# A change to a kernel

A Trainium2 kernel in raw Bass. Each change is traced through the code before it is run; then its result is given, and at the end why.

## The inputs

From the reference program:

~~~python
D_MODEL = 1024
BATCH = 1
SEQ = 256
DEPTH = 2
HEAD_DIM = 64
N_HEADS_GDN = 6
N_HEADS_DSW = 6
N_HEADS_SB = 4
D_GDN = N_HEADS_GDN * HEAD_DIM
D_DSW = N_HEADS_DSW * HEAD_DIM
D_SB = N_HEADS_SB * HEAD_DIM
D_MIX = D_GDN + D_DSW + D_SB
CONV_WIDTH = 4
GDN_CHUNK = 64
DSW_CONFIGS = ((128, 1), (512, 4), (2048, 16))
SB_BLOCK = 128
D_FF = 2816
N_EXPERTS = 8
TOP_K = 2
MOE_D_FF = 3584
PLE_DIM = 256
N_DENSE = (DEPTH + 1) // 2
N_MOE = DEPTH // 2
RMS_EPS = 1e-6
IN_SPLITS = (D_GDN,) * 4 + (N_HEADS_GDN,) * 2 + (D_DSW,) * 3 + (D_SB,) * 3
D_IN = 4 * D_GDN + 2 * N_HEADS_GDN + 3 * D_DSW + 3 * D_SB
kernel_name = 'hybrid_gdn_dilated_stickbreaking_moe'
F32 = jnp.float32
_drawn_inputs = setup_inputs
def setup_inputs(seed: int = 0) -> dict:
    key = jax.random.key(seed)
    ks = jax.random.split(key, 24)
    def nrm(k, shape, scale):
        return scale * jax.random.normal(k, shape, F32)
    dt = jnp.exp(jax.random.uniform(ks[6], (DEPTH, N_HEADS_GDN), F32, math.log(1e-3), math.log(1e-1)))
    return {
        'x': nrm(ks[0], (BATCH, SEQ, D_MODEL), 1.0),
        'p': nrm(ks[1], (DEPTH, BATCH, SEQ, PLE_DIM), 1.0),
        'attn_norm_w': 1.0 + nrm(ks[2], (DEPTH, D_MODEL), 0.02),
        'w_in': nrm(ks[3], (DEPTH, D_MODEL, D_IN), D_MODEL ** -0.5),
        'conv_w': nrm(ks[4], (DEPTH, CONV_WIDTH, 3 * D_GDN), CONV_WIDTH ** -0.5),
        'a_log': jnp.log(jax.random.uniform(ks[5], (DEPTH, N_HEADS_GDN), F32, 1.0, 16.0)),
        'dt_bias': dt + jnp.log(-jnp.expm1(-dt)),
        'gdn_norm_w': 1.0 + nrm(ks[7], (DEPTH, HEAD_DIM), 0.02),
        'dsw_norm_w': 1.0 + nrm(ks[8], (DEPTH, HEAD_DIM), 0.02),
        'sb_norm_w': 1.0 + nrm(ks[9], (DEPTH, HEAD_DIM), 0.02),
        'w_out': nrm(ks[10], (DEPTH, D_MIX, D_MODEL), D_MIX ** -0.5),
        'ffn_norm_w': 1.0 + nrm(ks[11], (DEPTH, D_MODEL), 0.02),
        'ffn_w1': nrm(ks[12], (N_DENSE, D_MODEL, D_FF), D_MODEL ** -0.5),
        'ffn_w3': nrm(ks[13], (N_DENSE, D_MODEL, D_FF), D_MODEL ** -0.5),
        'ffn_w2': nrm(ks[14], (N_DENSE, D_FF, D_MODEL), D_FF ** -0.5),
        'router_w': nrm(ks[15], (N_MOE, D_MODEL, N_EXPERTS), D_MODEL ** -0.5),
        'moe_w1': nrm(ks[16], (N_MOE, N_EXPERTS, D_MODEL, MOE_D_FF), D_MODEL ** -0.5),
        'moe_w3': nrm(ks[17], (N_MOE, N_EXPERTS, D_MODEL, MOE_D_FF), D_MODEL ** -0.5),
        'moe_w2': nrm(ks[18], (N_MOE, N_EXPERTS, MOE_D_FF, D_MODEL), MOE_D_FF ** -0.5),
        'ple_proj': nrm(ks[19], (DEPTH, PLE_DIM, D_MODEL), PLE_DIM ** -0.5),
        'ple_norm_w': 1.0 + nrm(ks[20], (DEPTH, D_MODEL), 0.02),
        'ple_gate': nrm(ks[21], (DEPTH, D_MODEL, D_MODEL), D_MODEL ** -0.5),
        'final_norm_w': 1.0 + nrm(ks[22], (D_MODEL,), 0.02),
    }
def setup_inputs(seed=0):
    import zlib
    import numpy as np
    out = dict(_drawn_inputs(seed))
    spreads = {}
    factors = {'gdn_norm_w': 18.714,
     'dsw_norm_w': 8.245,
     'sb_norm_w': 9.881,
     'ple_norm_w': 200.0,
     'final_norm_w': 22.621,
     'ffn_norm_w': 4.719}
    for name, (base, spread) in spreads.items():
        noise = np.random.default_rng([zlib.crc32(name.encode()), seed]).standard_normal(out[name].shape)
        drawn = base * np.exp(spread * noise) if base else spread * noise
        out[name] = jnp.asarray(drawn.astype(out[name].dtype))
    for name, factor in factors.items():
        out[name] = (out[name] * factor).astype(out[name].dtype)
    return out
~~~

## The kernel

This version passes the check below. Parts that the changes do not touch are left out, as marked.

~~~python
from contextlib import ExitStack
import numpy as np
import concourse.bass as bass
from concourse import mybir
ALU = mybir.AluOpType
ACT = mybir.ActivationFunctionType
F32 = mybir.dt.float32
F32R = mybir.dt.float32r
I32 = mybir.dt.int32
AX_X = mybir.AxisListType.X
P = 128
T, D = 256, 1024
NB = T // P
KC = D // P
DEPTH = 2
HD = 64
HG, HW, HS = 6, 6, 4
DG, DW, DS = HG * HD, HW * HD, HS * HD
CONV = 4
FF = 2816
NF = FF // P
NE, TOPK, MFF = 8, 2, 3584
NJ = MFF // 512
PLE = 256
EPS = 1e-6
SCALE = HD ** -0.5
SLOPES = [2.0 ** (-8.0 * (i + 1.0) / HW) for i in range(HW)]
WINDOWS = ((128, 1), (512, 4), (2048, 16))
FAR = -1e30
MORE = T * TOPK // (P + 1)
NI = NE + MORE + 1
FIRST = 4
RING = 6
LEAD = 4
SLOT = 2048
GS, GW = 4, 384
HEAD_PARTS = ((DG, HW, 0), (0, HG, NB * HW), (DG + DW, HS, NB * (HW + HG)))
OUT_CHUNKS = (3, 4, 5, 0, 1, 2, 6, 7)
OUT_TILES = ((0, 2, 1), (2, 1, 1), (3, 2, 3), (5, 1, 3), (6, 2, 2))
NLEV = 7
SMALL = 4
SIDE = 1 << SMALL
NBLK = P // SIDE
NSYS = NB * HG
NPAIR = NSYS * NBLK
CQ = 9
CA = 10
class Count:
    def __init__(self, sem):
        self.sem, self.k = sem, 0
    def up(self):
        self.k += 1
        return 1
    @property
    def n(self):
        return self.k
class Tiles:
    def __init__(self):
        self.at, self.filled, self.drained, self.last, self.phase = {}, 0, {"v": 0, "a": 0}, {}, "before"
    def add(self, key, bank, who):
        self.filled += 1
        for w in who:
            self.drained[w] += 1
        before = self.last.get(bank)
        self.at[key] = dict(bank=bank, filled=self.filled, before=before, phase=self.phase,
                            back=int(self.phase == "after" and before["phase"] == "round"),
                            drained={w: self.drained[w] for w in who})
        self.last[bank] = self.at[key]
    def drain(self, key, who):
        for w in who:
            self.drained[w] += 1
        self.at[key]["drained"] = {w: self.drained[w] for w in who}
def system_at(k, b):
    n = GW * (2 * (k % 2) + b) + P * (k // 2)
    return slice(n, n + P)
def group_heads(g):
    return [(2 * q + g // 2, g % 2, P * q) for q in range(3)]
def turn_tiles(t, occ, banks):
# ... lines 79 to 86 stand in the diff
    n = GS * (lev - SMALL) + g
    return [(kind, k) for kind, at in ASIDE for k, m in enumerate(at) if m == n]
def mixer_tiles(t, L):
    n = [0]
    def add(key, who):
        t.add(key, n[0] % 8, who)
        n[0] += 1
    turn_tiles(t, 3 * L, [(c, (4, 5, 6, 7)[c]) for c in EARLY + LATE] if L == 0 else [(c, c) for c in LATE])
    for b in range(NB):
        add(("J", L, b, 0), "a")
    add(("RB", L), "a")
    for c in range(3):
        add(("I", L, c), "a")
    add(("G", L), "v")
    for g in range(GS):
        add(("R", L, g), "v")
    for c in (3, 4, 5):
        add(("I", L, c), "a")
    add(("N2", L), "v")
    n[0] += 4
    add(("I", L, 6), "a")
    for g in range(GS):
        add(("KK", L, g), "v")
    add(("I", L, 7), "a")
    for g in range(GS):
        add(("QK", L, g), "v")
    add(("I", L, 8), "a")
    for c in range(2):
        add(("V", L, c), "a")
    add(("V", L, 2), "v")
    add(("I", L, 9), "a")
    for b in range(NB):
        add(("J", L, b, 1), "a")
    for k in range(HW):
        add(("D", L, k), "v")
    for k in range(HS):
        add(("Z", L, k), "a")
    for b in range(NB):
        add(("J", L, b, 2), "a")
    for lev in range(SMALL, NLEV):
        for g in range(GS):
            add(("P", L, lev, g), "a")
            if lev > SMALL:
                add(("Y", L, lev - 1, g), "a")
        for g in range(GS):
            add(("Y" if lev == NLEV - 1 else "X", L, lev, g), "v")
            for kind, k in aside(lev, g):
                if kind in WHO_ASIDE:
                    add((kind, L, k), WHO_ASIDE[kind])
    tail = [0]
    def beside_output(key, who):
        t.add(key, tail[0] % 4, who)
        tail[0] += 1
    for key, who in (("W0", "v"), ("OT", 0), ("OT", 1), ("S", "a"), ("KS0", "v"), ("KS1", "v"), ("U", "a"), ("QS0", "a"),
                     ("QS1", "a"), ("W1", "v"), ("O0", "a"), ("O1", "v"), ("OT", 4), ("OT", 2), ("OT", 3)):
        if key == "OT":
            beside_output((key, L, who), "av")
        else:
            beside_output((key, L), who)
    for m in range(2):
        for b in range(NB):
            t.add(("WO", L, b, m), 4 + 2 * m + b, "v")
        for c in (EARLY, LATE)[m]:
            t.add(("T", 3 * L + 1, c), c, "av")
def ple_tiles(t, L):
    for m in range(2):
        for b in range(NB):
            t.add(("PP", L, b, m), 2 * m + b, "")
        turn_tiles(t, 3 * L + 2, [(c, 4 + c) for c in (EARLY, LATE)[m]])
    for m in range(2):
        for b in range(NB):
            t.add(("PG", L, b, m), 4 + 2 * m + b, "a")
        for b in range(NB):
            t.drain(("PP", L, b, m), "v")
        if L == 0 and m == 0:
            turn_tiles(t, 3, [(c, c) for c in EARLY])
def gather_tiles(t, when):
    t.add(("GA", when, 0), 2, "av")
    t.add(("GA", when, 1), 3, "av")
def round_tiles(t, last):
# ... lines 167 to 212 left out
            tile["before"], tile["back"] = t.last[tile["bank"]], 1
# ... lines 214 to 217 left out
def plan_loads(tiles):
    order, until, turn = [], {}, {}
    early = [0]
    def add(key, tile, signal=False, behind=None):
# ... lines 222 to 228 left out
    for L in range(DEPTH):
# ... lines 230 to 236 left out
        add(("SCRATCH", L), ("CS", L, HS - 1), behind=("J", L, 1, 2))
        for m in range(2):
            add(("WO", L, m, 0), ("WO", L, 1, m), signal=True)
            add(("WO", L, m, 1), ("WO", L, 1, m))
# ... lines 241 to 264 left out
    before, signals = len(order), early[0]
# ... lines 266 to 273 left out
    after = order[before:]
    return dict(before=order[:before], each=each, after=after, last=last, until=until, turn=turn,
                per_signal=per_signal)
# ... lines 277 to 330 left out
def build(nc, x, stream, experts, columns, rows, final_w, consts, out):
# ... lines 332 to 334 left out
    in_round, after = plan["before"] + plan["each"], plan["before"] + plan["after"]
    load_at = {key: n for order in (in_round, after) for n, key in enumerate(order)}
# ... lines 337 to 339 left out
    kept_free = [n for n, key in enumerate(in_round) if key[0] == "SCRATCH"]
    with ExitStack() as ctx:
# ... lines 342 to 375 left out
        m_rows, xt_rows, x_inv_rows = (nc.dram_tensor(n, (NSYS * (P + 1), P), F32, kind="Internal").ap()
                                       for n in ("m_rows", "xt_rows", "x_inv_rows"))
        slots_dram = nc.dram_tensor("slots_dram", (P * NI, 1), I32, kind="Internal").ap()
        sizes = dict(xc=CQ * (T + 3) + 1, qkv=CQ * T, att=CA * T, z=NB * DG, dva=NB * HW * (HD + 1), sva=NB * DS,
                     dec=1536, mt=1536, xt=1536, xi=1536, ab=24, em=30, lnp=12, beta=12, g=12, gc=18, xa=12,
# ... lines 381 to 404 left out
        squares = area("xc", 0, 1536)
        pbuf = area("xc", 0, 1536)
        coupling, small_t, small, outer = (area("xc", 256 * i, 256) for i in range(4))
        vt = area("xc", 1536, NB * DG).rearrange("p (b c) -> p b c", b=NB)
        dec, mt, xt, xi = area("dec"), area("mt"), area("xt"), area("xi")
# ... lines 410 to 451 left out
        over = part(R0 + 20, 8)
# ... lines 453 to 455 left out
        gate = part(R0 + 68, 16).rearrange("p (b e) -> p b e", b=NB)
# ... lines 457 to 476 left out
        rest = part(place["xt"][0], 3 * D)
# ... lines 478 to 515 left out
        s_clear = [sem(f"inverse_rows_zeroed_{n}") for n in range(2)]
        s_mout, s_coupled = sem("couplings_written"), sem("couplings_landed")
        s_sinv = sem("small_inverses_ready")
        s_sout = [sem(f"small_inverses_written_{n}") for n in range(2)]
        s_xin = [sem(f"small_inverses_landed_{n}") for n in range(2)]
# ... lines 521 to 527 left out
        def bank(key, start=0, width=512):
# ... lines 529 to 531 left out
        def filled(eng, key, it=None, back=0):
            eng.wait_ge(s_fill, through(tiles.at[key]["filled"] - back * per_fill, it, per_fill))
        def drained(eng, key, who, it=None, back=0):
            eng.wait_ge(s_free[who], through(tiles.at[key]["drained"][who] - back * per_drain[who], it, per_drain[who]))
        class Split:
            def __init__(self, one):
                self.one, self.next, self.end, self.order = one, 0, n_before + LEAD, in_round
            def in_round(self):
                assert self.next == n_before + LEAD
                self.end = n_before + per_load + LEAD
            def after(self):
                assert self.next == self.end
                self.next, self.end, self.order = n_before + LEAD, len(after), after
            def one_more(self, it):
                if self.next in kept_free:
                    self.next += 1
                self.one(self.next, it)
                self.next += 1
            def ahead(self, count):
                for _ in range(count):
                    self.one_more(None)
            def behind(self, key, it=None, most=RING):
                now = tiles.at[key]["filled"]
                end = min(self.next + most, self.end)
                while self.next < end and (self.next < LEAD or plan["turn"][self.order[self.next - LEAD]] <= now):
                    if self.next in kept_free:
                        self.next += 1
                    else:
                        self.one_more(it)
        def loads_through(n):
            return n + 1 - sum(m <= n for m in kept_free)
        def loads_of_slot(n):
            return n // RING + 1 - sum(m <= n and (n - m) % RING == 0 for m in kept_free)
        def split_upper(n, it):
            nc.scalar.wait_ge(s_land[n % RING], through(16 * loads_of_slot(n), it, 16 * laps))
            nc.scalar.copy(whi[:, n % RING, :], raw[:, n % RING, :]).then_inc(s_hi, 1)
        def split_lower(n, it):
            nc.vector.wait_ge(s_hi, through(loads_through(n), it, per_load))
            nc.vector.tensor_tensor(wlo[:, n % RING, :], raw[:, n % RING, :], whi[:, n % RING, :].bitcast(F32),
                                    ALU.subtract).then_inc(s_lo, 1)
        def ready(eng, key, it=None):
            eng.wait_ge(s_lo, through(loads_through(load_at[key]), it, per_load))
        def upper_ready(eng, key, it=None):
            eng.wait_ge(s_hi, through(loads_through(load_at[key]), it, per_load))
        def weights(key, start, width):
            n = load_at[key] % RING
            return whi[:, n, start:start + width], wlo[:, n, start:start + width]
        def joined(ap, lev, odd):
            w = 1 << lev
            return ap.rearrange("p (c two w) -> p c two w", two=2, w=w)[:, :, odd, :]
        def packed(ap, lev):
            return ap.rearrange("p (c w) -> p c w", w=1 << lev)
        def rows_of_systems(ap):
            return ap.rearrange("(s p) i -> p s i", p=P + 1)[0:P]
        def diagonal_blocks(ap):
            r = (P + 1) * P // NBLK
            flat = ap.rearrange("a i -> (a i)").rearrange("(q r) -> q r", r=r)
            return flat[:, 0:SIDE * P].rearrange("q (j c) -> q j c", c=P)[:, :, 0:SIDE]
        def square(ap):
            return ap[0:NPAIR].rearrange("p (j i) -> p j i", i=SIDE)
        block = ctx.enter_context(nc.Block())
        @block.sync
        def _(sp):
            sp.dma_start(h[:, :, :], x.rearrange("(b p) c -> p b c", p=P)).then_inc(s_in, 16)
            sp.dma_start(cst[:, 0:P], consts[:, 0:P]).then_inc(s_small, 16)
            sp.dma_start(cols[:, :], columns).then_inc(s_small, 16)
            sp.dma_start(rws[:, :], rows).then_inc(s_small, 16)
            def load(src, order, n, it=None):
                if n >= RING:
                    kind, what = plan["until"][order[n - RING]]
                    if kind == "tile":
                        filled(sp, what, it)
                    else:
                        sp.wait_ge(s_used, through(what, it, per_signal))
                sp.dma_start(raw[:, n % RING, :], src).then_inc(s_land[n % RING], 16)
            def expert_slot(e, key):
                return experts[bass.ds(e * per_load + expert_place(key), 1), :, :].rearrange("a p f -> (a p) f")
            def of_round(e, following, it):
                for k in range(RING, per_load + RING):
                    key = plan["each"][k % per_load]
                    of_next = k >= per_load or key[0] in "AB" and key[2] == 0
                    load(expert_slot(following if of_next else e, key), in_round + plan["each"], n_before + k, it)
            def blocks_out_and_in(L):
                drained(sp, ("KK", L, GS - 1), "v")
# ... lines 616 to 631 stand in the diff
                    continue
                load(experts[expert_place(key)] if n >= n_stream else stream[loads_through(n) - 1], in_round, n)
                if n == 2:
# ... lines 635 to 642 stand in the diff
            more = sp.value_load(table[0:1, MORE + 2:MORE + 3], min_val=0, max_val=MORE)
            with sp.If(more > 0):
                with sp.Fori(0, more) as r:
                    e = sp.value_load(table[0:1, bass.ds(r, 1)], min_val=0, max_val=NE - 1)
                    following = sp.value_load(table[0:1, bass.ds(r + 1, 1)], min_val=0, max_val=NE - 1)
                    of_round(e, following, r + NE - 1)
            e = sp.value_load(table[0:1, bass.ds(more, 1)], min_val=0, max_val=NE - 1)
            for k in range(RING, len(plan["after"])):
                key = plan["after"][k]
                load(expert_slot(e, key) if k < plan["last"] else stream[n_stream - DEPTH + k - plan["last"]], after,
                     n_before + k, more + NE - 1)
            filled(sp, ("WO", 1, 1, 1))
            sp.dma_start(finw, final_w).then_inc(s_fw, 16)
            for b in range(NB):
                sp.wait_ge(s_res, b + 1)
                sp.dma_start(out[P * b:P * b + P, :], res[:, b, :]).then_inc(s_out, 16)
            sp.wait_ge(s_out, 16 * NB)
        @block.gpsimd
        def _(pool):
            st = Count(s_pstep)
            def rstd(occ):
                pool.wait_ge(s_sumsq, 2 * NB * (occ + 1))
                nc.gpsimd.tensor_tensor(area("rs", 68, 2), area("rs", 64, 2), area("rs", 66, 2),
                                        ALU.add).then_inc(st.sem, st.up())
                pool.wait_ge(st.sem, st.n)
                nc.gpsimd.tensor_scalar(area("rs", 70, 2), area("rs", 68, 2), 1.0 / D, EPS, ALU.mult,
                                        ALU.add).then_inc(st.sem, st.up())
                pool.wait_ge(st.sem, st.n)
                nc.gpsimd.tensor_tensor(area("rstd", 0, 2), area("rs", 70, 2), area("rs", 32, 2), ALU.pow).then_inc(s_rstd, 1)
            def head_rstd(L):
                _, count, start = HEAD_PARTS[0]
                width = NB * count
                pool.wait_ge(s_oss, 3 * L + 1)
                nc.gpsimd.tensor_scalar(area("ss", 32 + start, width), area("ss", start, width), 1.0 / HD, EPS, ALU.mult,
                                        ALU.add).then_inc(st.sem, st.up())
                pool.wait_ge(st.sem, st.n)
                nc.gpsimd.tensor_tensor(area("rs", start, width), area("ss", 32 + start, width), area("rs", 32, width),
                                        ALU.pow).then_inc(s_ors, 1)
            def small_inverses(L):
                drained(pool, ("N2", L), "v")
                nc.gpsimd.memset(small[0:NPAIR], 0.0).then_inc(st.sem, st.up())
                pool.wait_ge(st.sem, st.n)
                nc.gpsimd.memset(small[0:NPAIR, 0:SIDE * SIDE:SIDE + 1], 1.0).then_inc(st.sem, st.up())
                pool.wait_ge(st.sem, st.n)
                pool.wait_ge(s_coupled, 16 * L + 16)
                m, x, u = square(coupling).rearrange("p j i -> p i j"), square(small), square(outer)
                for a in range(SIDE - 1, 0, -1):
                    shape = [NPAIR, SIDE - a, a]
                    nc.gpsimd.tensor_tensor(u[:, 0:SIDE - a, 0:a], m[:, a:a + 1, 0:a].broadcast_to(shape),
                                            x[:, a:SIDE, a:a + 1].broadcast_to(shape), ALU.mult).then_inc(st.sem, st.up())
                    pool.wait_ge(st.sem, st.n)
                    ins = nc.gpsimd.tensor_tensor(x[:, a:SIDE, 0:a], x[:, a:SIDE, 0:a], u[:, 0:SIDE - a, 0:a],
                                                  ALU.subtract)
                    if a > 1:
                        ins.then_inc(st.sem, st.up())
                        pool.wait_ge(st.sem, st.n)
                    else:
                        ins.then_inc(s_sinv, 1)
                pool.wait_ge(s_sinv, 2 * L + 1)
                nc.gpsimd.tensor_copy(square(small_t), small[0:NPAIR].rearrange("p (j i) -> p i j", i=SIDE)).then_inc(s_sinv, 1)
            def mixers(L):
                rstd(3 * L)
                def scaled_channels(first, end):
                    for t in range(first, end):
                        drained(pool, ("I", L, t), "a")
                        own = [c for c in (2 * t, 2 * t + 1) if c < CQ + CA]
                        for c in own:
                            ins = nc.gpsimd.tensor_tensor(channel(c), channel(c), rrow, ALU.mult)
                        ins.then_inc(s_scaled, 1)
                scaled_channels(0, 3)
                if L == 0:
                    pool.wait_ge(s_cst, 16)
                    nc.gpsimd.memset(part(place["xt"][0], NSYS * (P + 1)), 0.0).then_inc(st.sem, st.up())
                    pool.wait_ge(st.sem, st.n)
                    for rows_out, signal in ((xt_rows, s_clear[0]), (x_inv_rows, s_clear[1])):
                        pool.dma_start(rows_out.rearrange("a i -> (a i)").rearrange("(p c) -> p c", p=P),
                                       part(place["xt"][0], NSYS * (P + 1))).then_inc(signal, 16)
                for g in range(GS):
                    pool.wait_ge(s_dexp, GS * L + g + 1)
                    d = dec[:, GW * g:GW * g + GW].rearrange("p (s i) -> p s i", s=3)
# ... lines 723 to 740 left out
                for lev in range(SMALL, NLEV):
                    for g in range(GS):
# ... lines 743 to 745 left out
                        for kind, k in aside(lev, g):
                            if kind == "scales":
# ... lines 748 to 803 left out
        def residual_ready(eng, occ, b, m, items):
            if occ == 0:
                eng.wait_ge(s_in, 16)
            elif occ in (1, 4):
                drained(eng, ("WO", occ // 3, b, m), "v")
# ... lines 809 to 815 left out
        def _(act):
# ... lines 817 to 850 left out
            def mixers(L):
# ... lines 852 to 857 left out
                    squares_of(0, 1)
                else:
                    squares_of(3, 1)
                    turned_residual(3, LATE)
                split.behind(("T", 3 * L, 3))
                token_major(L, 0)
                act.wait_ge(s_gin, L + 1)
                nc.scalar.activation(area("em"), area("em"), ACT.Exp).then_inc(s_gexp, 1)
                act.wait_ge(s_gadd, L + 1)
                nc.scalar.activation(area("lnp"), area("e1", 0, 12), ACT.Ln).then_inc(s_gln, 1)
                def channels(t):
                    filled(act, ("I", L, t))
                    for c in (2 * t, 2 * t + 1):
                        if c < CQ + CA:
                            ins = nc.scalar.copy(channel(c), bank(("I", L, t), T * (c % 2), T))
                    ins.then_inc(s_free["a"], 1)
                    split.behind(("I", L, t))
                def silu(j):
                    act.wait_ge(s_conv, CQ * L + 3 * j + 3)
                    v = qkv[:, 3 * j:3 * j + 3, :]
                    nc.scalar.activation(v, v, ACT.Silu).then_inc(s_silu, 1)
                filled(act, ("RB", L))
                nc.scalar.copy(rrow, bank(("RB", L), 0, T)).then_inc(s_free["a"], 1)
                channels(0)
                channels(1)
                channels(2)
                silu(0)
                channels(3)
                silu(1)
                act.wait_ge(s_gx, L + 1)
                nc.scalar.activation(area("eg"), area("gx"), ACT.Exp).then_inc(s_eg, 1)
                for g in range(GS):
                    drained(act, ("R", L, g), "v")
                    d = dec[:, GW * g:GW * g + GW]
                    nc.scalar.activation(d, d, ACT.Exp).then_inc(s_dexp, 1)
                channels(4)
                drained(act, ("J", L, 1, 0), "a")
                nc.scalar.activation(area("z"), area("z"), ACT.Silu).then_inc(s_zg, 1)
                channels(5)
                act.wait_ge(s_n2, L + 1)
                nc.scalar.activation(area("nk").rearrange("p (b h) -> p b h", b=NB), key_squares, ACT.Sqrt).then_inc(s_nk, 1)
                channels(6)
                channels(7)
                silu(2)
                channels(8)
                for b in range(NB):
                    filled(act, ("V", L, b))
                    nc.scalar.copy(vt[:, b, :], bank(("V", L, b), 0, DG)).then_inc(s_free["a"], 1)
                channels(9)
                token_major(L, 1)
                def beside(kind, k):
                    if kind == "exp":
                        act.wait_ge(s_nm, 2 * L + k // 3 + 1)
                        for b in range(NB):
                            v = prob(L, k)[:, 0:P] if b == 0 else prob(L, k)[:, P:384]
                            ins = nc.scalar.activation(v, v, ACT.Exp, scale=SCALE, bias=area("nm", HW * b + k, 1))
                        ins.then_inc(s_dex, 1)
                    elif kind == "log1p":
                        for j in range(2):
                            ins = nc.scalar.activation(es_pair(L, j), es_pair(L, j), ACT.Ln, bias=1.0)
                        ins.then_inc(s_zl, 1)
                    elif kind == "CS":
                        grown(k)
                    elif kind == "splits":
                        split.ahead(1)
                def grown(k):
                    drained(act, ("CS", L, k), "v")
                    nc.scalar.activation(zs(k), zs(k), ACT.Exp).then_inc(s_ze, 1)
                def turned_output(c):
                    first, count, _ = OUT_TILES[c]
                    filled(act, ("OT", L, c))
                    nc.scalar.copy(xh[:, T * first:T * first + T * count],
                                   bank(("OT", L, c), 0, T * count)).then_inc(s_free["a"], 1)
                def head_roots(n):
                    _, count, start = HEAD_PARTS[n]
                    roots = area("ss", 32 + start, NB * count)
                    if n == 1:
                        act.wait_ge(s_oss, 3 * L + 3)
                        nc.scalar.activation(roots, roots, ACT.Sqrt).then_inc(s_osr, 1)
                    else:
# ... lines 938 to 947 stand in the diff
                    ins = nc.scalar.activation(es_pair(L, j), es_pair(L, j), ACT.Exp, scale=-1.0)
                ins.then_inc(st.sem, st.up())
                for k in range(3):
                    beside("exp", k)
                token_major(L, 2)
                act.wait_ge(st.sem, st.n)
                for lev in range(SMALL, NLEV):
                    for g in range(GS):
                        at = slice(GW * g, GW * g + GW)
                        filled(act, ("P", L, lev, g))
                        nc.scalar.copy(pbuf[:, at], bank(("P", L, lev, g), 0, GW)).then_inc(s_free["a"], 1)
                        if lev > SMALL:
                            filled(act, ("Y", L, lev - 1, g))
                            nc.scalar.copy(xt[:, at], bank(("Y", L, lev - 1, g), 0, GW)).then_inc(s_free["a"], 1)
                    for g in range(GS):
                        for kind, k in aside(lev, g):
                            beside(kind, k)
                turned_output(0)
                turned_output(1)
                filled(act, ("S", L))
                nc.scalar.copy(s1, bank(("S", L), 0, 192)).then_inc(s_free["a"], 1)
                filled(act, ("U", L))
                nc.scalar.copy(o[:, :, DG + DW:D],
                               bank(("U", L)).rearrange("p (b c) -> p b c", b=NB)).then_inc(s_free["a"], 1)
                for parity in range(2):
                    key = (f"QS{parity}", L)
                    filled(act, key)
                    for k in range(parity, HG, 2):
                        ins = nc.scalar.activation(qs[:, k * HD:k * HD + HD], bank(key, k // 2 * HD, HD), ACT.Copy,
                                                   scale=area("eg", k, 1))
                    ins.then_inc(s_free["a"], 1)
                split.ahead(1)
                filled(act, ("O0", L))
                nc.scalar.copy(o[:, 0, 0:DG], bank(("O0", L), 0, DG)).then_inc(s_free["a"], 1)
                head_roots(2)
                split.ahead(1)
                head_roots(1)
                for c in (4, 2, 3):
                    turned_output(c)
                squares_of(3 * L + 1, 0)
                split.behind(("WO", L, 1, 0))
                turned_residual(3 * L + 1, EARLY)
                squares_of(3 * L + 1, 1)
                turned_residual(3 * L + 1, LATE)
                if L == 0:
                    split.behind(("WO", L, 1, 1))
            def ple(L, items=None):
                occ = 3 * L + 2
                squares_of(occ, 0, items)
                turned_residual(occ, EARLY, items)
                squares_of(occ, 1, items)
                turned_residual(occ, LATE, items)
                split.behind(("PP", L, 1, 1), items)
                act.wait_ge(s_rstd, occ + 1)
                for m in range(2):
                    for b in range(NB):
                        key = ("PG", L, b, m)
                        filled(act, key, items)
                        if m:
                            drained(act, ("PP", L, b, 0), "v", items)
                        nc.scalar.activation(sig[b], bank(key), ACT.Sigmoid,
                                             scale=area("rstd", b, 1)).then_inc(s_free["a"], 1)
                    if m == 0:
                        split.behind(key, items)
                        squares_of(occ + 1, 0)
                        if L == 0:
                            turned_residual(3, EARLY)
            mixers(0)
            for f in range(NF):
                act.wait_ge(s_ffa, f + 1)
                nc.scalar.activation(ffs[f % 2], ffs[f % 2], ACT.Silu).then_inc(s_ffs, 1)
                split.behind(("H", f))
            split.behind(("Y2", 1, 1))
            ple(0)
            nc.scalar.copy(rh, cols[:, COL_ROUTER:NCOL]).then_inc(s_router, 1)
            mixers(1)
            filled(act, ("LG",))
            nc.scalar.copy(logits, bank(("LG",), 0, T)[0:NE]).then_inc(s_free["a"], 1)
            act.wait_ge(s_rstd, 5)
            for b in range(NB):
# ... lines 1028 to 1030 left out
            split.behind(("WO", 1, 1, 1))
# ... lines 1032 to 1099 left out
        def _(dve):
# ... lines 1101 to 1181 left out
            def squares_of_qk(L):
                dve.wait_ge(s_silu, 3 * L + 2)
                nc.vector.tensor_tensor(squares, area("qkv", 0, 1536), area("qkv", 0, 1536), ALU.mult).then_inc(s_sq, 1)
# ... lines 1185 to 1240 left out
            def delta(L):
                def beside(kind, k):
                    if kind == "E":
                        filled(dve, ("E", L, k))
                        nc.vector.tensor_tensor(prob(L, k), bank(("E", L, k), 0, 384), cc("mult"),
                                                ALU.mult).then_inc(s_free["v"], 1)
                    elif kind == "F":
                        filled(dve, ("F", L, k))
                        f = bank(("F", L, k), 0, NB * (HD + 1)).rearrange("p (b e) -> p b e", b=NB)
# ... lines 1250 to 1253 left out
                    elif kind == "squares":
                        drained(dve, ("F", L, HW - 1), "v")
                        head_squares(L, 0)
                    elif kind == "scales":
                        head_scales(L, 0)
                    elif kind == "gate":
# ... lines 1260 to 1264 left out
                    elif kind == "softplus":
# ... lines 1266 to 1270 left out
                    elif kind == "CS":
                        filled(dve, ("CS", L, k))
                        nc.vector.tensor_tensor(zs(k), zs(k), bank(("CS", L, k), 0, 384),
# ... lines 1274 to 1282 left out
                for lev in range(SMALL, NLEV):
                    for g in range(GS):
# ... lines 1285 to 1288 left out
                        v = joined((xt if last else xi)[:, at], lev, int(last))
# ... lines 1290 to 1383 left out
            def mixers(L):
# ... lines 1385 to 1420 left out
                for m in range(2):
                    for b in range(NB):
                        add_to_residual(("WO", L, b, m), b, m)
                    if m == 0:
                        split.behind(("WO", L, 1, m))
                    turned_residual(3 * L + 1, (EARLY, LATE)[m])
                if L == 0:
                    split.behind(("WO", L, 1, 1))
# ... lines 1429 to 1498 left out
            def row_numbers():
# ... lines 1500 to 1514 left out
                for k in range(TOPK):
                    nc.vector.tensor_tensor(chosen[:, 0, k], ranked[:, k], item_of, ALU.mult).then_inc(st.sem, st.up())
                    nc.vector.tensor_tensor(chosen[:, 1, k], ranked[:, k], past, ALU.mult).then_inc(st.sem, st.up())
                    nc.vector.tensor_tensor(chosen[:, 2, k], ranked[:, k], gate, ALU.mult).then_inc(st.sem, st.up())
# ... lines 1519 to 1567 left out
            nc.vector.tensor_tensor(gate, exl, den.unsqueeze(2).broadcast_to([P, NB, NE]),
# ... lines 1569 to 1576 left out
            nc.vector.tensor_copy(gati[:, :, 0:NE], gate).then_inc(st.sem, st.up())
            step()
            first_selection()
            split.behind(("WO", 1, 1, 1))
# ... lines 1581 to 1595 left out
            for b in range(NB):
                nc.vector.tensor_tensor(oprd[:, b], osel, pos1[:, b, :].unsqueeze(1).broadcast_to(shape),
                                        ALU.mult).then_inc(st.sem, st.up())
                nc.vector.tensor_tensor(oprd[:, 2 + b], osel, gate[:, b, :].unsqueeze(1).broadcast_to(shape),
# ... lines 1600 to 1673 left out
        def _(pe):
            def opened(key, it=None):
                before = tiles.at[key]["before"]
# ... lines 1677 to 1711 left out
            def both_blocks(keys, name, width, items=None, turned=None, between=None):
                for half in range(2):
                    upper_ready(pe, name + (half,), items)
                    for b, key in enumerate(keys):
# ... lines 1716 to 1735 left out
            def projections(L):
# ... lines 1737 to 1772 left out
                for b in range(NB):
                    for c in range(HG):
                        ins = pe.matmul(bank(("N2", L), 2 * HG * b + 2 * c, 2), squares[:, T * c + P * b:T * c + P * b + P],
# ... lines 1776 to 1822 left out
            def delta(L):
# ... lines 1824 to 1841 left out
                def beside(kind, k):
                    if kind in ("E", "F", "CS"):
                        opened((kind, L, k))
                    if kind == "E":
                        pe.wait_ge(s_dex, HW * L + k + 1)
                        for s in range(3):
                            ins = pe.transpose(bank(("E", L, k), P * s, P), prob(L, k)[:, P * s:P * s + P], ident)
                        ins.then_inc(s_fill, 1)
                    elif kind == "F":
                        drained(pe, ("E", L, k), "v")
                        w = HD + 1
                        pr = prob(L, k)
                        pe.matmul(bank(("F", L, k), 0, w), pr[:, 0:P], dva[:, 0, k, :], start=True, stop=True)
                        pe.matmul(bank(("F", L, k), w, w), pr[:, P:T], dva[:, 0, k, :], start=True, stop=False)
                        pe.matmul(bank(("F", L, k), w, w), pr[:, T:384], dva[:, 1, k, :], start=False,
                                  stop=True).then_inc(s_fill, 1)
                    elif kind == "CS":
                        pe.wait_ge(s_sps, HS * L + k + 1)
                        pe.matmul(bank(("CS", L, k), 0, 384), cc("from"), es(L, k), start=True, stop=False)
                        pe.matmul(bank(("CS", L, k), P, P), ones, es(L, k)[:, T:384], start=False, stop=True).then_inc(s_fill, 1)
# ... lines 1862 to 1871 left out
                def output_products(m, *chunks):
                    for k in chunks:
                        if k in (0, 4):
                            ready(pe, ("WO", L, m, k // 4))
                        elif k == 6:
                            ready(pe, ("WO", L, m, 1))
                        for c, (first, _, _) in enumerate(OUT_TILES):
                            if k == first:
                                drained(pe, ("OT", L, c), "v")
                        for b in range(NB):
                            key = ("WO", L, b, m)
                            if k == 0:
                                opened(key)
                            ins = product(bank(key), x_part(T * k + P * b, P), weights(("WO", L, m, k // 4), 512 * (k % 4), 512),
# ... lines 1886 to 1890 left out
                for lev in range(SMALL, NLEV):
                    for g in range(GS):
                        pe.wait_ge(s_cm, GS * ((NLEV - SMALL) * L + lev - SMALL) + g + 1)
                        if lev == SMALL:
                            pe.wait_ge(s_xin[0], 16 * L + 16)
                        else:
                            drained(pe, ("X", L, lev - 1, g), "v")
                        group("P", lev, g, cm, xi)
                        if lev > SMALL:
                            group("Y", lev - 1, g, xi, None)
                    for g in range(GS):
                        if lev == SMALL:
                            pe.wait_ge(s_xin[1], 16 * L + 16)
# ... lines 1904 to 1906 left out
                        if lev < NLEV - 1:
                            update("X", lev, g, xt, pbuf, 0)
                        else:
                            update("Y", lev, g, pbuf, xt, 1)
                        for kind, k in aside(lev, g):
                            beside(kind, k)
                def heads_of(key, wait, lhs, rhs, out=None, which=range(HG)):
                    opened(key)
                    wait()
                    for n, k in enumerate(which):
# ... lines 1917 to 1924 left out
                heads_of(("W0", L), lambda: (drained_y(), pe.wait_ge(s_vt, NB * L + 1)), system(xt, 0),
# ... lines 1926 to 1930 left out
                         lambda k: ps[lanes(k), tiles.at[("S", L)]["bank"], HD * (k // 2):HD * (k // 2) + HD])
# ... lines 1932 to 1947 left out
                heads_of(("W1", L), lambda: pe.wait_ge(s_rr, L + 1), system(xt, 1), lambda k: rr[:, HD * k:HD * k + HD])
# ... lines 1949 to 2173 left out
def kernel(**inputs):
# ... lines 2175 to 2184 left out
    def load(key):
# ... lines 2186 to 2194 left out
        if kind in ("WO", "PG"):
            L, m, half = key[1:]
            w = k_major(a["w_out" if kind == "WO" else "ple_gate"][L][:, 512 * m:512 * m + 512])
            if kind == "WO":
# ... lines 2199 to 2210 left out
    for key in plan["each"]:
# ... lines 2212 to 2238 left out
~~~

## The check

Each version is built for the chip and then run in the instruction-level simulator with its race detector on. The run must end, and the outputs must be finite and agree with the reference within bounds. A version can fail by a data race, a semaphore race, a deadlock, NaN or inf, wrong values, a read of memory that it has not written, or a refusal by the build. The simulator fills memory that was never written with NaN and refuses most reads of bytes that still belong to an earlier tile.

## Change 1, to the kernel above

~~~diff
--- before.py
+++ after.py
@@ -79,8 +79,8 @@
     for c, bank in banks:
         t.add(("T", occ, c), bank, "av")
 EARLY, LATE = (0, 1), (2, 3)
-ASIDE = (("exp", (-1, -1, -1, 0, 0, 0)), ("E", (0, 1, 2, 3, 4, 5)), ("F", (1, 2, 3, 4, 5, 6)), ("log1p", (4,)),
-         ("softplus", (6, 6, 7, 7)), ("CS", (8, 9, 10, 11)), ("squares", (7,)), ("scales", (10,)), ("gate", (9,)),
+ASIDE = (("exp", (-1, -1, -1, 0, 0, 0)), ("E", (0, 0, 1, 2, 3, 4)), ("F", (1, 1, 2, 3, 4, 5)), ("log1p", (4,)),
+         ("squares", (5,)), ("softplus", (6, 6, 7, 7)), ("CS", (8, 9, 10, 11)), ("scales", (8,)), ("gate", (9,)),
          ("splits", (2, 6)))
 WHO_ASIDE = {"E": "v", "F": "v", "CS": "v"}
 def aside(lev, g):
@@ -616,16 +616,6 @@
                 sp.dma_start(rows_of_systems(m_rows), mt.rearrange("p (s i) -> p s i", i=P)).then_inc(s_mout, 16)
                 sp.wait_ge(s_mout, 16 * L + 16)
                 sp.dma_start(square(coupling), diagonal_blocks(m_rows)).then_inc(s_coupled, 16)
-            def inverses_out_and_in(L):
-                for i in range(2):
-                    sp.wait_ge(s_clear[i], 16)
-                sp.wait_ge(s_sinv, 2 * L + 1)
-                sp.dma_start(diagonal_blocks(x_inv_rows), square(small)).then_inc(s_sout[0], 16)
-                sp.wait_ge(s_sinv, 2 * L + 2)
-                sp.dma_start(diagonal_blocks(xt_rows), square(small_t)).then_inc(s_sout[1], 16)
-                for i, (to, source) in enumerate(((xi, x_inv_rows), (xt, xt_rows))):
-                    sp.wait_ge(s_sout[i], 16 * L + 16)
-                    sp.dma_start(to.rearrange("p (s i) -> p s i", i=P), rows_of_systems(source)).then_inc(s_xin[i], 16)
             for n in range(n_before + RING):
                 key = in_round[n]
                 if key[0] == "SCRATCH":
@@ -635,8 +625,6 @@
                     sp.dma_start(cst[:, P:NCONST], consts[:, P:NCONST]).then_inc(s_cst, 16)
                 if key[0] == "J" and key[2:] == (2, 0):
                     blocks_out_and_in(key[1])
-                if key[0] == "WO" and key[2:] == (0, 1):
-                    inverses_out_and_in(key[1])
             with sp.Fori(0, NE - 1) as e:
                 of_round(e, e + 1, e)
             sp.wait_ge(s_tab, 1)
@@ -938,10 +926,17 @@
                         act.wait_ge(s_oss, 3 * L + 2)
                         nc.scalar.activation(roots, area("ss", start, NB * count), ACT.Sqrt, scale=1.0 / HD,
                                              bias=cc("eps")).then_inc(s_osr, 1)
+                for i, (out_rows, block_inverses) in enumerate(((x_inv_rows, small), (xt_rows, small_t))):
+                    act.wait_ge(s_clear[i], 16)
+                    act.wait_ge(s_sinv, 2 * L + i + 1)
+                    act.dma_start(diagonal_blocks(out_rows), square(block_inverses)).then_inc(s_sout[i], 16)
                 for k in range(HS):
                     filled(act, ("Z", L, k))
                     nc.scalar.activation(es(L, k), bank(("Z", L, k), 0, 384), ACT.Abs, scale=SCALE)
                     nc.scalar.mul(zs(k), bank(("Z", L, k), 0, 384), SCALE).then_inc(s_free["a"], 1)
+                for i, (whole, in_rows) in enumerate(((xi, x_inv_rows), (xt, xt_rows))):
+                    act.wait_ge(s_sout[i], 16 * L + 16)
+                    act.dma_start(whole.rearrange("p (s i) -> p s i", i=P), rows_of_systems(in_rows)).then_inc(s_xin[i], 16)
                 split.ahead(1)
                 drained(act, ("Z", L, HS - 1), "a")
                 for j in range(2):
~~~

### Trace

1. The diff in order.
 - `ASIDE`: `E` goes from slots 0..5 to (0,0,1,2,3,4), `F` from (1..6) to (1,1,2,3,4,5), `squares` from 7 to 5 (now listed before `softplus`), `scales` from 10 to 8. This touches PSUM banks, `s_fill`, `s_free`, `s_oss`, `s_ors`, `prob` and `ss`.
 - SP loses `inverses_out_and_in`: waits on `s_clear`, `s_sinv`, `s_sout` and four DMAs.
 - SP loses the call after the load of `("WO", L, 0, 1)`.
 - ACT gains the two outward DMAs and their waits before the four `Z` reads, and the two inward DMAs after them.

2. New side work, by slot n = 4*(lev-4)+g:
 - n=0: exp3, exp4, exp5, E0, E1.
 - n=1: E2, F0, F1.
 - n=2: E3, F2, splits.
 - n=3: E4, F3.
 - n=4: E5, F4, log1p.
 - n=5: F5, squares.
 - n=6 and 7: softplus, with splits at 6.
 - n=8: CS0, scales.
 - n=9: CS1, gate.
 `mixer_tiles`, PE, DVE and ACT all take this one `aside` order, so the fill and drain numbers follow the issue order. No `E` or `F` crosses into another level's `P` group out of step with the plan.

3. Could the banks form a cycle? For L=0 the tile counter before `P` at level 4 is 2+1+3+1+4+3+1+4+1+4+1+4+1+3+1+2+6+4+2 = 48, so bank 0.
 - Level 4: P0..P3 in 0..3, X0 4, E0 5, E1 6, X1 7, E2 0, F0 1, F1 2, X2 3, E3 4, F2 5, X3 6, E4 7, F3 0.
 - The tile before E2 is P0, drained by ACT before its side work. Before E3 is X0, before F2 is E0, before X3 is E1, before E4 is X1, before F3 is E2. DVE drains each of these at a slot already passed.
 - Level 5: P0 1, Y0 2, P1 3, Y1 4, P2 5, Y2 6, P3 7, Y3 0. Their predecessors are F0, F1, X2, E3, F2, X3, E4, F3, all drained by n=3.
 - Then X0 1, E5 2, F4 3, X1 4, F5 5, X2 6, X3 7, over tiles that ACT drained in its copy loop.
 All twelve E and F tiles stand before level 6 under both tables, so the counter there and everything in the tail keep their banks. No cycle in these edges.

4. Is an input of the earlier E tiles ready? `pe.wait_ge(s_dex, HW * L + k + 1)` for E1 and E2 needs exp1 and exp2, issued before `token_major(L, 2)`. E3 at n=2 needs exp3, which ACT issues at n=0. F0 at n=1 has `drained(pe, ("E", L, k), "v")`. DVE writes `prob` for E0 at n=0 after that tile's fill. F1 likewise needs E1, drained at n=0. F5 at n=5 needs E5 from n=4. Each count is reached by earlier work.

5. Does `squares` at n=5 come too soon? On DVE at n=5 the order is F5, then squares, which begins with `drained(dve, ("F", L, HW - 1), "v")`. That covers the normalised output of all six window heads. The scratch of `head_squares` is in a left-out line; the printed lines show no overlap with the softplus buffers. The first `s_oss` increment of the layer stays first: ACT's waits for 3L+2 and 3L+3 come after the delta loop.

6. Can `scales` at n=8 hang? Pool is to make `s_ors` in its own aside at (6,0), from `s_oss >= 3L+1` made by DVE at n=5. DVE reaches n=8 after PE has run all four level-6 `P` groups, the last of which needs the `s_cm` of (6,3). Pool issues that right before its (6,0) side work. So the reciprocal roots may not yet be issued when DVE asks, but what pool waits for there is the `s_oss` of n=5, which DVE has already raised, so DVE's wait ends. The `ss` and `rs` columns 0..11 belong to part 0, while ACT's roots take the parts starting at 12 and 24.

7. The moved DMAs: can ACT wait for ever on `s_sinv >= 2L+1`? Pool raises it after `drained N2` and `s_coupled >= 16L+16`. The latter comes from SP, after loading `("J", L, 2, 0)` and waiting for the `KK` drains. That load precedes SCRATCH and the `WO` loads, where SP formerly did this work. ACT has by then issued all ten `I` drains, the `J` part-1 copies and `silu(2)`. `KK` stands before I7 in PE order, which ACT has already consumed. The load order itself (lines 230 to 236) is left out, but a slot freed six loads earlier belongs to projections ahead of J2. Pool's lines 723 to 740 are also left out; its printed requirements contain nothing ACT does later. No printed cycle.

8. Are the outgoing bytes complete? The first DMA reads `small` after count 2L+1, raised by the last subtraction, which followed waits on each earlier step. The second reads `small_t` after 2L+2, raised by the transposing copy. For L=1 the thresholds are 3 and 4. Both match the two increments per layer.

9. DRAM ordering. The zero rows come from pool DMAs with `s_clear[i]` at 16; ACT waits for each before writing diagonal blocks. The Trainium skill's DMA page says that one queue does not order a DMA that reads bytes behind the earlier DMA that writes them, and that the full semaphore does. Each inward DMA follows `act.wait_ge(s_sout[i], 16 * L + 16)`, so a full count stands between write and read. In layer 1 the outward writes could overtake layer 0's inward reads. ACT earlier consumed level-5 `P` tiles, filled after PE had waited for both `s_xin`, so those reads had landed.

10. SBUF targets. The zero source is 12*129 = 1548 words, all `xt` and 12 words of the area behind it. ACT waits for both `s_clear` counts before either inward DMA, so no clearing read is open. Neither `Z` operation writes `xi`, `xt`, `small` or `small_t` by its printed name.

11. `pbuf` covers `xc` 0..1535, over `small_t` at 256..511 and `small` at 512..767. Could ACT's first `pbuf` copy overwrite bytes still being sent? ACT itself has waited for both `s_sout` before reaching that loop. Pool's use of `coupling` and `outer` ended before `s_sinv`.

12. What went with SP's removed waits? SP's next `m_rows` write, in layer 1, must follow layer 0's coupling read. It waits for the layer-1 `KK` drain on DVE, which comes after layer-0 X tiles, PE's `s_xin` wait, ACT's `s_sinv` wait and pool's `s_coupled` wait. The chain is whole. The weight loads keep their own slot waits.

13. Legality: these are plain fp32 copies with no cast or transpose. The Trainium skill's DMA page names SP and ACT as the two HWDGE issuers. The 96x16 short runs are 1536 per side, far below 65,535 per engine.

14. No fault found. The riskiest access is the overwriting of `small_t` by `pbuf`, closed by `act.wait_ge(s_sout[i], 16 * L + 16)`. The remaining risk is in left-out lines: pool's order before `small_inverses`, and the scratch of `head_squares`. The forecast is a pass.

Verdict before the run: it passes the check (chance of passing: 83 in 100).

### Result

The version failed with a data race.

~~~text
RaceCondition: Single-core race (core 0)
WRITE(x_inv_rows) without proper synchronization with prior op WRITE(x_inv_rows) that updates inverse_rows_zeroed_1 to 16, but this WRITE only waited on inverse_rows_zeroed_1 >= 0. Both are SDMA packets (numbered per (queue, engine) ring, over the whole run, in the order their producers registered them): prior is packets on SWDGE queue 0 (qPoolDynamic) engines 0,1,2,3,4,5,6,7,8,9,10,11,12,13,14,15 (#1 on engine 0); current is packets on HWDGE queue of Activation (qActDynamicHW) engines 0,1,2,3,4,5,6,7,8,9,10,11,12,13,14,15 (#0 on engine 0): different DMA queues, and nothing but a waited semaph [cut]
Prior Instruction I-1544 :  PL DMACopy out=[dt.float32@x_inv_rows_set:[[1548, 128], [1, 1548]]] in=[dt.float32@work_set+12328:[[15778, 128], [1, 1548]]] queue=qPoolDynamic mode=Copy oob_is_err=True cce_op=AluOpType.bypass single_packet=False ant_dge_precooked=False  update:S[inverse_rows_zeroed_1]+=16
Current Instruction I-2047 : ACT DMACopy wait:S[small_inverses_ready]>=1 out=[dt.float32@x_inv_rows_set:[[2064, 96], [128, 16], [1, 16]]] in=[dt.float32@work_set+512:[[15778, 96], [16, 16], [1, 16]]] queue=qActDynamicHW mode=Copy oob_is_err=True cce_op=AluOpType.bypass single_packet=False ant_dge_precooked=True  update:S[small_inverses_written_0]+=16
~~~

## Trying a fix

The message sets pool's zeroing DMA of `x_inv_rows`, which raises `inverse_rows_zeroed_1` to 16, against ACT's DMA into the same rows; ACT's known count of that semaphore is 0. The message is cut after "a waited semaph". Pool's loop pairs `xt_rows` with `s_clear[0]` and `x_inv_rows` with `s_clear[1]`. The added ACT loop lists `x_inv_rows` first, so `act.wait_ge(s_clear[i], 16)` waits for the zeroing of the other tensor. SP's removed code waited for both counts before its first write, which hid the reversed order. Step 9 took the indices as matching, which is false. The inverses may land before the zeros and be erased. Each outward write needs its own tensor's count, 16 on `s_clear[1 - i]`. `s_sout` and `s_xin` keep one pairing throughout, so only this line is mended.

~~~diff
--- before.py
+++ after.py
@@ -928,5 +928,5 @@
                                              bias=cc("eps")).then_inc(s_osr, 1)
                 for i, (out_rows, block_inverses) in enumerate(((x_inv_rows, small), (xt_rows, small_t))):
-                    act.wait_ge(s_clear[i], 16)
+                    act.wait_ge(s_clear[1 - i], 16)
                     act.wait_ge(s_sinv, 2 * L + i + 1)
                     act.dma_start(diagonal_blocks(out_rows), square(block_inverses)).then_inc(s_sout[i], 16)
~~~

ACT now waits for `inverse_rows_zeroed_1` before writing `x_inv_rows` and for `inverse_rows_zeroed_0` before `xt_rows`. Both waits still precede the inward DMAs over the zero source in `xt`. Pool issues both zeroing DMAs without any dependence on ACT's new position in the printed lines, so no new cycle appears. What remains is a second fault behind the first, most likely from the earlier `squares` and `scales`, whose scratch lies in left-out lines. A pass is likelier. Chance of passing: 82 in 100.

The patched version passed the check.

The run confirms that `act.wait_ge(s_clear[1 - i], 16)` removes the race; the forecast's second fault, a guess at left-out lines, did not appear. The patched version was not run on a chip. The patch cures the fault and gives up no part of the change. Waiting for both counts before the loop would serve as well.

## Why change 1 failed

The deciding rule is in the message and in the Trainium skill's DMA page: between DMAs on different queues, only a waited semaphore whose count shows that the earlier DMA's data has landed orders them. `s_sinv` cannot replace it, since pool raises it without a printed wait on either clearing.

Before the change, `for i in range(2)` took both counts ahead of the first write, so the pairing did not matter. A chip has no such order either: a late zero could erase the small inverses. How often that would happen was not run.

The trace in hindsight. Step 9 went wrong: "The zero rows come from pool DMAs with `s_clear[i]` at 16; ACT waits for each before writing diagonal blocks." Writing out i=0 with its tensor and its semaphore, from the two printed tuples, would have shown the mismatch. The step applied the correct rule to the wrong semaphore.

Step 12 asked what left with SP's waits but passed over the loop that took both clears first. Step 10 is true for the inward DMAs and for the source in `xt`, since both counts are in by then, but it does not cover the first outward write. At i=1 both counts had been awaited, so the second outward write was not exposed.

Step 3's count of 48 and its banks hold on a recount, as do the 1548 words and the 1536 runs. Step 14's riskiest access was not the exposed one, and the patched version passed with that access unchanged. Its "No fault found" and its placing of the remaining risk in left-out lines are false: the fault stood in the printed tuples.

To carry over. When a loop that waits for all of several semaphores before any DMA is folded into a loop with one wait per DMA, write out tensor and semaphore for each index on both the producing and the waiting side, because the two tuples may be ordered differently.
